# A change to a kernel

A Trainium2 kernel in raw Bass. Each change is traced through the code before it is run; then its result is given, and at the end why.

## The inputs

From the reference program:

~~~python
D_MODEL = 1024
BATCH = 1
SEQ = 512
DEPTH = 1
CTX_LEN = 256
GRID_W = 64
EPS = 1e-6
DN_HEADS = 8
DN_DK = 128
DN_DV = 128
DN_QK = DN_HEADS * DN_DK
DN_V = DN_HEADS * DN_DV
DN_CONV = 3
DN_CHUNK = 64
ATTN_HEADS = 8
ATTN_KV_HEADS = 2
ATTN_GROUP = ATTN_HEADS // ATTN_KV_HEADS
ATTN_DH = 128
ATTN_Q = ATTN_HEADS * ATTN_DH
ATTN_KV = ATTN_KV_HEADS * ATTN_DH
Q_BLOCK = 128
ROPE_THETA = 10000.0
ROPE_FREQS = ATTN_DH // 4
FFN_HIDDEN = 2816
FFN_RES_WEIGHT = 0.5
N_MOD = 9
IN_SIZES = (2 * DN_QK + DN_V, DN_V, 4 * DN_HEADS, ATTN_Q, 2 * ATTN_KV, 2 * D_MODEL)
IN_W = 2 * DN_QK + DN_V + DN_V + 4 * DN_HEADS + ATTN_Q + 2 * ATTN_KV + 2 * D_MODEL
kernel_name = 'hybrid_deltanet_gqa_macaron_prefix_block'
_drawn_inputs = setup_inputs
def setup_inputs(seed: int = 0) -> dict:
    key = jax.random.key(seed)
    ks = jax.random.split(key, 28)
    f32 = jnp.float32
    def nrm(i, shape, std):
        return std * jax.random.normal(ks[i], shape, f32)
    def gain(i, shape):
        return 1.0 + 0.1 * jax.random.normal(ks[i], shape, f32)
    dt = jnp.exp(jax.random.uniform(ks[15], (DEPTH, 2, DN_HEADS), f32, math.log(1e-3), math.log(1e-1)))
    return {
        'x': nrm(0, (BATCH, SEQ, D_MODEL), 1.0),
        'c': nrm(1, (BATCH, D_MODEL), 1.0),
        'ctx': nrm(2, (BATCH, CTX_LEN, D_MODEL), 1.0),
        'c_ctx': nrm(3, (D_MODEL,), 1.0),
        'w_mod': nrm(4, (DEPTH, D_MODEL, N_MOD * D_MODEL), 0.5 * D_MODEL ** -0.5),
        'b_mod': nrm(5, (DEPTH, N_MOD * D_MODEL), 0.01),
        'ffn1_pre': gain(6, (DEPTH, D_MODEL)),
        'ffn1_post': gain(7, (DEPTH, D_MODEL)),
        'ffn1_w_gu': nrm(8, (DEPTH, D_MODEL, 2 * FFN_HIDDEN), D_MODEL ** -0.5),
        'ffn1_w_down': nrm(9, (DEPTH, FFN_HIDDEN, D_MODEL), FFN_HIDDEN ** -0.5),
        'mix_pre': gain(10, (DEPTH, D_MODEL)),
        'mix_post': gain(11, (DEPTH, D_MODEL)),
        'w_in': nrm(12, (DEPTH, D_MODEL, IN_W), D_MODEL ** -0.5),
        'dn_conv': nrm(13, (DEPTH, DN_CONV, 2 * DN_QK + DN_V), DN_CONV ** -0.5),
        'dn_a_log': jnp.log(jax.random.uniform(ks[14], (DEPTH, 2, DN_HEADS), f32, 1.0, 16.0)),
        'dn_dt_bias': dt + jnp.log(-jnp.expm1(-dt)),
        'dn_out_norm': gain(16, (DEPTH, DN_DV)),
        'w_dn_out': nrm(17, (DEPTH, DN_V, D_MODEL), DN_V ** -0.5),
        'attn_q_norm': gain(18, (DEPTH, ATTN_DH)),
        'attn_k_norm': gain(19, (DEPTH, ATTN_DH)),
        'w_attn_out': nrm(20, (DEPTH, ATTN_Q, D_MODEL), ATTN_Q ** -0.5),
        'w_out': nrm(21, (DEPTH, D_MODEL, D_MODEL), D_MODEL ** -0.5),
        'ffn2_pre': gain(22, (DEPTH, D_MODEL)),
        'ffn2_post': gain(23, (DEPTH, D_MODEL)),
        'ffn2_w_gu': nrm(24, (DEPTH, D_MODEL, 2 * FFN_HIDDEN), D_MODEL ** -0.5),
        'ffn2_w_down': nrm(25, (DEPTH, FFN_HIDDEN, D_MODEL), FFN_HIDDEN ** -0.5),
    }
def setup_inputs(seed=0):
    import zlib
    import numpy as np
    out = dict(_drawn_inputs(seed))
    spreads = {}
    factors = {'b_mod': 3.823,
     'ffn1_post': 3.426,
     'attn_q_norm': 8.0,
     'attn_k_norm': 8.0,
     'ffn2_pre': 2.87,
     'ffn2_post': 3.91,
     'dn_out_norm': 3.493}
    for name, (base, spread) in spreads.items():
        noise = np.random.default_rng([zlib.crc32(name.encode()), seed]).standard_normal(out[name].shape)
        drawn = base * np.exp(spread * noise) if base else spread * noise
        out[name] = jnp.asarray(drawn.astype(out[name].dtype))
    for name, factor in factors.items():
        out[name] = (out[name] * factor).astype(out[name].dtype)
    return out
~~~

## The kernel

This version passes the check below. Parts that the changes do not touch are left out, as marked.

~~~python
import numpy as np
import concourse.bass as bass
from concourse import mybir
from concourse.alu_op_type import AluOpType as ALU
from contextlib import ExitStack
ACT = mybir.ActivationFunctionType
AX = mybir.AxisListType
F32 = mybir.dt.float32
F32R = mybir.dt.float32r
BF16 = mybir.dt.bfloat16
I32 = mybir.dt.int32
P = 128
D = 1024
KT = D // P
CTX, SEQ = 256, 512
T = CTX + SEQ
NC_CTX, NC_X = CTX // P, SEQ // P
NCH = NC_CTX + NC_X
EPS = 1e-6
H = 8
HKV = 2
DH = 128
HID = 2816 // P
FCH = [8, 8, 6]
RING = 4
N_FFN = 2 * HID + 3 * KT
B_FFN1 = 0
B_QKV = B_FFN1 + N_FFN
N_ITEM = HKV + H
# ... lines 30 to 42 left out
LEVELS = 7
LOG_SET, SILU_SET, SIGMOID_SET = "natural_log_exp_and_others", "silu_and_others", "sigmoid_and_others"
TRB = (4, 5, 7)
# ... lines 46 to 50 left out
G_CONV, G_BETA, G_GC, G_BEG, G_KD, G_DCY = 0, 9, 21, 33, 45, 57
NG = 69
class Blk:
    def __init__(self, base, it, j):
        at = base + j
        self.n = at + it * 4
        self.raw = at % RING
        self.pair = at % 2
        self.turn = at // 2 + it * 2
        self.load = at // RING + it
        self.base, self.it, self.j = base, it, j
    def ahead(self, d):
        return Blk(self.base, self.it, self.j + d)
def build(nc, W, WMOD, XT, VEC, CONV, CA, CB, OUT, XS, GR):
    ctx = ExitStack()
    with ctx:
        base0 = 16512
        def at(name, kb, shape, dt=F32):
            return nc.alloc_sbuf_tensor_at(name, [P] + shape, dt, offset=base0 + int(kb * 1024))
# ... lines 70 to 83 left out
        cb = at("cb", 87.5, [14 * P + 2 * SEQ])
        w_mod = at("w_mod", 87.5, [2, KT, P])
# ... lines 86 to 92 stand in the diff
        g_hi = at("g_hi", 124, [8, T], F32R)
        g_lo = at("g_lo", 148, [8, T], F32R)
# ... lines 95 to 131 left out
        bg = at("bg", 196, [NCH, 48])
        bgt = at("bgt", 197.25, [3, 96])
        o_dn = at("o_dn", 116, [H, SEQ])
        g_row = at("g_row", 94, [2, NCH, P])
# ... lines 136 to 143 stand in the diff
        d_os = at("d_os", 162, [SEQ])
        d_kd = at("d_kd", 168, [2, NCH, P])
        d_rs = at("d_rs", 168, [SEQ + T])
        d_at = at("d_at", 174, [2, NC_X, P])
        d_qd = at("d_qd", 178, [2, NC_X, P])
        d_ktok = at("d_ktok", 182, [NCH, P])
        d_vtok = at("d_vtok", 185, [NCH, P])
# ... lines 151 to 154 left out
        d_st = at("d_st", 202.25, [2, P])
        d_rhs = at("d_rhs", 203.25, [2, P])
# ... lines 157 to 163 stand in the diff
        odn_hi = at("odn_hi", 164, [H, SEQ], F32R)
        odn_lo = at("odn_lo", 180, [H, SEQ], F32R)
# ... lines 166 to 174 left out
        ps = ctx.enter_context(nc.psum_tensor("ps", [P, 8, 512], F32))
        S = {}
        def s(name):
            if name not in S:
                S[name] = sem(name)
            return S[name]
# ... lines 181 to 251 left out
        def _(g):
# ... lines 253 to 269 left out
            g.dma_start(cb[:], CB).then_inc(s("cb_loaded"), 16)
# ... lines 271 to 273 left out
            def rows_load(h):
                g.dma_start(g_row[:].rearrange("p d c n -> p (d c n)"),
                            GR[bass.ds(h, 1)].rearrange("b r n -> b (r n)").to_broadcast([P, 2 * NCH * P])).then_inc(s("d_row"), 16)
            def swap_halves(i):
                g.wait_ge(s("at_nrm"), i + 1)
                if i >= 2:
                    g.wait_ge(s("at_rot"), i - 1)
# ... lines 281 to 284 left out
            g.wait_ge(s("ba_rowc"), 1)
            g.dma_start(GR.rearrange("h r n -> r h n"), g_out[0:96, :]).then_inc(s("rows_stored"), 16)
            for i in range(6, N_ITEM):
                swap_halves(i)
            g.wait_ge(s("rows_stored"), 16)
            g.wait_ge(s("at_rot"), N_ITEM)
            rows_load(0)
# ... lines 292 to 299 stand in the diff
                g.wait_ge(s("d_e1"), h * 2 + 2)
                g.tensor_tensor(d_t[:, 1], d_t[:, 1], bc(hn[:, G_BETA + 6:G_BETA + 12]), ALU.mult).then_inc(s("d_eb1"), 1)
# ... lines 302 to 305 left out
                def level(lv):
                    g.tensor_tensor(d_s[lv % 2][:], d_l[:, 0], off_mask[:, lv, :].unsqueeze(1).to_broadcast([P, NCH, P]),
                                    ALU.mult).then_inc(s("lvl"), 1)
                g.wait_ge(s("t_set"), h * 3 + 3)
                level(1)
                level(2)
                for lv in range(3, LEVELS):
# ... lines 313 to 320 left out
                    if lv == 5:
                        g.wait_ge(s("d_tokc"), h * 2 + 2)
# ... lines 323 to 326 left out
                    g.wait_ge(s("sv_q"), h * 18 + 3 * (lv - 2))
                    level(lv)
                g.wait_ge(s("lvl"), h * 6 + 6)
                g.tensor_tensor(d_l[:, 0], d_vtok[:], bc(hc[:, G_BETA:G_BETA + 6]), ALU.mult).then_inc(s("d_vb"), 1)
# ... lines 331 to 337 left out
        def _(a):
            zero, one, eps, eps_q = (small[:, i:i + 1] for i in range(4))
            def split(b):
                a.wait_ge(w_loaded[b.raw], (b.load + 1) * 16)
                a.activation(w_hi[:, b.pair], raw[:, b.raw], ACT.Copy).then_inc(s("w_hi"), 1)
            def step(b):
                a.wait_ge(s("gemm_done"), b.n + 1)
                if not (isinstance(b.n, int) and b.n + 2 >= NBLK):
                    split(b.ahead(2))
# ... lines 347 to 363 left out
            def rstd(r, lo):
# ... lines 365 to 373 left out
                a.activation(n_rs[:, lo:T], n_rs[:, lo:T], ACT.Exp, scale=-0.5).then_inc(s("rstd"), 1)
            def mod_row(k):
# ... lines 376 to 378 left out
                a.activation(m0_row[0:2, k % 2, :], ps[0:2, 6 + k % 2, 0:2 * P], ACT.Copy).then_inc(s("mod_rowc"), 1)
            def pre_norm(r, p, lo):
# ... lines 381 to 386 left out
                for k in range(KT):
# ... lines 388 to 399 left out
                    a.activation(h_hi[:, k, lo:T], n_t2[:, k % 2, lo:T], ACT.Copy).then_inc(s("h_rounded"), 1)
            def ffn(i, b0, seg_list, peel_last):
                lo = seg_list[0][0]
                for kind, b, n, c, hid in ffn_parts(b0):
                    lastpart = peel_last and kind == "down" and c == 2
                    def up(it):
                        for j in range(4):
# ... lines 407 to 410 left out
                            else:
                                a.wait_ge(psum_read[blk.pair], blk.turn + 2)
                                p_ = it * 2 + j // 2
                                a.activation(cols(g_hi, g2_hi, i, bass.ds(p_, 1), lo, T), gt[:, lo:T], ACT.Copy).then_inc(s("g_rounded"), 1)
# ... lines 415 to 453 left out
            def item_rstd(i):
                w = item_width(i)
                a.wait_ge(s("at_ss"), i + 1)
                if w == T:
                    a.activation(i_rs[i % 2][:, 0:CTX], ps[:, 4, 0:CTX], ACT.Ln, bias=eps, scale=1.0 / DH)
                    a.activation(i_rs[i % 2][:, CTX:T], ps[:, 5, 0:SEQ], ACT.Ln, bias=eps, scale=1.0 / DH).then_inc(s("at_ln"), 1)
# ... lines 460 to 463 left out
                a.activation(i_rs[i % 2][:, 0:w], i_rs[i % 2][:, 0:w], ACT.Exp, scale=-0.5).then_inc(s("at_rs"), 1)
            def item_hi(i):
                if i == HKV:
                    a.wait_ge(s("x_spilled"), 16)
                a.wait_ge(s("at_sum"), i + 1)
                if i < HKV:
                    a.activation(k_hi[:, i, 0:CTX], a_kc[:, i], ACT.Copy)
                    a.activation(k_hi[:, i, CTX:T], a_t1[:], ACT.Copy).then_inc(s("at_hi"), 1)
                else:
                    a.activation(q_hi[:, i - HKV], a_t1[:], ACT.Copy).then_inc(s("at_hi"), 1)
            def gates_take():
# ... lines 475 to 477 left out
                a.activation(bt[0:16, 0, :], ba[0:16, :], ACT.Exp, scale=-1.0).then_inc(s("ba_e"), 1)
                a.activation(small[32:48, 8:9], vec[32:48, V_ALOG:V_ALOG + 1], ACT.Exp).then_inc(s("ba_e"), 1)
            def gates_softplus():
                a.wait_ge(s("ba_abs"), 2)
                a.activation(bt[32:48, 0, :], bt[32:48, 0, :], ACT.Exp, scale=-1.0).then_inc(s("ba_e"), 1)
                a.wait_ge(s("ba_e"), 3)
                a.activation(bt[32:48, 0, :], bt[32:48, 0, :], ACT.Ln, bias=one[32:48]).then_inc(s("ba_e"), 1)
            def gates_exp():
                a.wait_ge(s("ba_gc"), 1)
                a.activation(bgt[:, 1, :], bgt[:, 0, :], ACT.Exp).then_inc(s("ba_x"), 1)
# ... lines 488 to 492 left out
                a.activation(bgt[:, 2, :], bgt[:, 2, :], ACT.Exp).then_inc(s("ba_x"), 1)
            for m in range(N_ITEM + 1):
# ... lines 495 to 503 left out
                if m >= 3:
                    item_hi(m - 3)
                if m == 5:
                    gates_exp()
            for j in range(HKV):
                blk = Blk(B_V, 0, j)
                if j == 0:
                    item_rstd(N_ITEM - 1)
                else:
                    item_hi(N_ITEM - 1)
                step(blk)
                read_out(blk, lambda l, h_: v_raw[j][:, l:h_], segs_all)
                if j == 0:
                    item_hi(N_ITEM - HKV)
            for j in range(HKV):
                a.wait_ge(s("at_vt"), j + 1)
                a.activation(a_v[:, :, j, :].rearrange("p (b c) n -> p b c n", b=2),
                             ps[:, 2 * j:2 * j + 2, 0:384].rearrange("p b (c n) -> p b c n", c=3), ACT.Copy).then_inc(s("at_vc"), 1)
            def evac_pt(i):
                a.wait_ge(s("at_tr"), i + 1)
                t = i % 4
                a.activation(a_pt[i // 4 % 2][:, :, P * t:P * t + P].rearrange("p (b c) n -> p b c n", b=2),
                             ps[:, 0:2, 0:384].rearrange("p b (c n) -> p b c n", c=3), ACT.Copy)\
                 .then_inc(s("at_pt"), 1)
            def out_head(n):
                a.wait_ge(s("at_pv"), n + 1)
                a.activation(o_at[:, n, :], ps[:, 2 + n % 2, 0:SEQ], ACT.Copy).then_inc(s("o_at"), 1)
            for i in range(4 * H):
                t = i % 4
                a.wait_ge(s("at_max"), i + 1)
                a.activation(a_p[:, i % 2, :].rearrange("p (b n) -> p b n", b=2),
                             ps[:, 4 + 2 * (i % 2):6 + 2 * (i % 2), 0:384],
                             ACT.Exp, bias=a_m[:, 1, t:t + 1], scale=DH ** -0.5,
                             accum_out=a_m[:, 2, t:t + 1]).then_inc(s("at_p"), 1)
                if i:
                    evac_pt(i - 1)
                if i >= 4 and t == 2:
                    out_head(i // 4 - 1)
            evac_pt(4 * H - 1)
            out_head(H - 1)
            def take(b):
                a.wait_ge(s("gemm_done"), b.n + 1)
                a.wait_ge(s("conv"), b.it * 3 + (4 if b.j == 5 else b.j))
                a.activation(d_up[:, 1:CTX + 1], bank(b, 0), ACT.Copy)
                a.activation(d_up[:, CTX + 3:T + 3], bank(b, 1), ACT.Copy).then_inc(psum_read[b.pair], 1)
            def round_attention(k0, k1):
                for k in range(k0, k1):
                    a.activation(oat_hi[:, k], o_at[:, k], ACT.Copy).then_inc(s("o_rounded"), 1)
            def take_first(b):
                a.wait_ge(s("gemm_done"), b.n + 1)
                a.wait_ge(s("conv"), b.it * 3 + 3)
                a.activation(d_up[:, CTX + 3:T + 3], bank(b, 1), ACT.Copy).then_inc(psum_read[b.pair], 1)
                split(b.ahead(2))
            def decay(h, d):
                a.wait_ge(s("d_mn"), h * 4 + (2 * d + 1))
# ... lines 559 to 565 stand in the diff
                a.activation(d_c[:, 0, CTX + 2:], d_c[:, 0, CTX + 2:], ACT.Silu).then_inc(s("d_silu"), 1)
                a.wait_ge(s("d_silu"), h * 3 + 1)
# ... lines 568 to 575 left out
            def dn_head(h, final):
# ... lines 577 to 583 left out
                a.activation(d_rs[:], d_rs[:], ACT.Exp, scale=-0.5).then_inc(s("d_rstd"), 1)
                split(b[2].ahead(2))
                a.wait_ge(s("d_row"), h * 16 + 16)
                for d in range(2):
                    a.activation(d_qd[:, d], g_row[:, d, NC_CTX:], ACT.Exp).then_inc(s("d_qe"), 1)
# ... lines 589 to 595 left out
                a.activation(d_ktok[:, 0:3].rearrange("p c n -> p (c n)"), ps[:, 2, 0:384], ACT.Copy)
                a.activation(d_ktok[:, 3:6].rearrange("p c n -> p (c n)"), ps[:, 7, 0:384], ACT.Copy).then_inc(s("d_tokc"), 1)
# ... lines 598 to 608 stand in the diff
                    x = a.activation(d_l[:, 1, c], d_vtok[:, c], ACT.Identity, scale=hc[:, G_BETA + 6 + c:G_BETA + 7 + c])
                    if c == NCH - 1:
                        x.then_inc(s("d_vb"), 1)
# ... lines 612 to 619 stand in the diff
                        (decay if i % 2 == 0 else decay_out)(h + 1, (i - 6) // 6)
                for t in range(NCH):
                    for d in range(2):
                        a.wait_ge(s("sc_t"), h * 12 + 2 * t + d + 1)
                        a.activation(d_vn[:, d, t % 2], ps[:, 4 + d, P:2 * P], ACT.Copy, scale=-1.0 if t else 1.0).then_inc(s("sc_n"), 1)
# ... lines 625 to 634 left out
                a.activation(d_os[:], ps[:, 7, :], ACT.Ln, bias=eps, scale=1.0 / DH).then_inc(s("d_ln"), 1)
                a.wait_ge(s("d_ln"), h * 2 + 2)
                a.activation(d_os[:], d_os[:], ACT.Exp, scale=-0.5).then_inc(s("od_rstd"), 1)
# ... lines 638 to 640 left out
            a.activation(d_up[:, CTX + 3:T + 3], bank(first[0], 1), ACT.Copy).then_inc(psum_read[first[0].pair], 1)
# ... lines 642 to 652 left out
            def merged(it):
                a.wait_ge(s("merged"), it + 1)
                a.activation(m_hi[:, bass.ds(it, 1), :].rearrange("p a n -> p (a n)"), m_b[:], ACT.Copy).then_inc(s("m_rounded"), 1)
# ... lines 656 to 661 left out
            for k in range(H):
                a.activation(odn_hi[:, k], o_dn[:, k], ACT.Copy).then_inc(s("o_rounded"), 1)
# ... lines 664 to 694 left out
        def _(v):
# ... lines 696 to 699 left out
            def step(b):
                if not (isinstance(b.n, int) and b.n + 2 >= NBLK):
                    split(b.ahead(2))
# ... lines 703 to 780 left out
            def ffn(i, b0, seg_list, peel_last, mod_from=None):
                lo = seg_list[0][0]
                u0 = mod_from
                pairs = i * HID
                ys = 2 * KT * i
                for kind, b, n, c, hid in ffn_parts(b0):
                    lastpart = peel_last and kind == "down" and c == 2
                    def up(it, b=b, c=c, hid=hid, u0=u0):
                        for j in range(4):
# ... lines 790 to 792 left out
                            else:
                                v.wait_ge(s("gemm_done"), blk.n + 1)
                                v.wait_ge(psum_read[1 - blk.pair], blk.ahead(-1).turn + 2)
                                v.wait_ge(s("g_ready"), it * 2 + (pairs + hid + j // 2 + 1))
# ... lines 797 to 801 left out
                                v.wait_ge(s("g_rounded"), it * 2 + (pairs + hid + j // 2 + 1))
# ... lines 803 to 842 left out
            v.tensor_scalar(small[:, 16:24], vec[:, V_BMOD + KT:V_BMOD + 2 * KT], 1.0, None, ALU.add).then_inc(s("bias1"), 1)
            for j in range(KT // 2):
# ... lines 845 to 847 left out
                v.tensor_tensor(n_sq[:, j % 2], n_each[:, 2 * j % 4], n_each[:, 2 * j % 4 + 1], ALU.add).then_inc(s("sq_pair"), 1)
# ... lines 849 to 881 left out
            for k in range(KT):
                v.wait_ge(s("mod_mm"), k + 1)
                v.tensor_scalar(mod[:, k, :], ps[:, 4 + k % 2, 0:2], vec[:, V_BMOD + k:V_BMOD + k + 1], None, ALU.add)
                v.scalar_tensor_tensor(drv[:, 0, k, :], ps[:, 4 + k % 2, 2:4], small[:, 16 + k:17 + k],
                                       vec[:, V_PRE1 + k:V_PRE1 + k + 1].to_broadcast([P, 2]), ALU.add, ALU.mult).then_inc(s("mod_out"), 1)
# ... lines 887 to 907 left out
            def item_rotate(i):
                if i == HKV:
                    v.wait_ge(s("x_spilled"), 16)
                if i:
                    v.wait_ge(s("at_rot"), i)
                    v.wait_ge(s("at_hi"), i)
                v.wait_ge(s("at_nrm"), i + 1)
                v.tensor_tensor(a_t1[:], i_n[i % 2][:], rope_c, ALU.mult)
                v.wait_ge(s("at_swap"), 64 * (i + 1))
                v.tensor_tensor(a_t2[:], a_sw[i % 2][:], rope_s, ALU.mult).then_inc(s("at_t2"), 1)
                v.wait_ge(s("at_t2"), i + 1)
                v.tensor_tensor(a_t1[:], a_t1[:], a_t2[:], ALU.add).then_inc(s("at_sum"), 1)
            def item_low(i):
                v.wait_ge(s("at_hi"), i + 1)
                if i < HKV:
                    v.tensor_tensor(k_lo[:, i, 0:CTX], a_kc[:, i], k_hi[:, i, 0:CTX].bitcast(F32), ALU.subtract)
                    v.tensor_tensor(k_lo[:, i, CTX:T], a_t1[:], k_hi[:, i, CTX:T].bitcast(F32), ALU.subtract)\
                     .then_inc(s("at_rot"), 1)
                else:
                    v.tensor_tensor(q_lo[:, i - HKV], a_t1[:], q_hi[:, i - HKV].bitcast(F32), ALU.subtract)\
                     .then_inc(s("at_rot"), 1)
            def gates_abs():
# ... lines 930 to 932 left out
                v.tensor_scalar(ba[32:48, :], ba[32:48, :], vec[32:48, V_DT:V_DT + 1], None, ALU.add).then_inc(s("ba_abs"), 1)
# ... lines 934 to 965 left out
            def gates_tables():
# ... lines 967 to 971 left out
                v.wait_ge(s("ba_x"), 4)
                for d in range(2):
                    last = v.tensor_copy(gall[:, :, G_KD + 6 * d:G_KD + 6 * d + 6], hc_of(bgt[:, 2], d))
                last.then_inc(s("gall"), 1)
            for m in range(N_ITEM + 3):
                if m < N_ITEM + 2:
                    step(Blk(B_QKV, 0, m))
                if m == 0:
                    gates_abs()
                if m == 1:
                    gates_softplus()
                if m == 4:
                    gates_tokens()
                if m == 5:
                    gates_sums()
                if m >= 3:
                    item_rotate(m - 3)
                if 2 <= m < N_ITEM + 2:
                    item_norm(m - 2)
                if m >= 3:
                    item_low(m - 3)
                if m == 6:
                    gates_tables()
                if m == N_ITEM + 2:
                    step(Blk(B_QKV, 0, m))
                if m == 8:
                    v.wait_ge(s("ba_row"), 1)
                    v.tensor_copy(g_out[0:96, :], ps[0:96, 6, 0:P]).then_inc(s("ba_rowc"), 1)
            def normalise(i):
# ... lines 1001 to 1006 left out
            for i in range(4 * H):
# ... lines 1008 to 1012 left out
                v.tensor_scalar(a_m[:, 1, t:t + 1], a_m[:, 0, t:t + 1], -DH ** -0.5, None, ALU.mult)\
                 .then_inc(s("at_max"), 1)
                if i:
                    normalise(i - 1)
            normalise(4 * H - 1)
            def bc(x):
                return x.unsqueeze(2).to_broadcast([P, x.shape[1], P])
            v.wait_ge(s("gall"), 1)
            v.wait_ge(s("conv_loaded"), 16)
# ... lines 1022 to 1026 left out
            def tables_next(h):
                v.tensor_copy(hn[:], gall[:, bass.ds(h, 1), :].rearrange("p a n -> p (a n)")).then_inc(s("hc"), 1)
                v.wait_ge(s("hc"), h * 2 + 1)
            def tables(h):
                v.tensor_copy(hc[:], hn[:]).then_inc(s("hc"), 1)
# ... lines 1032 to 1036 left out
            def conv_tap(h, j, i):
# ... lines 1038 to 1045 left out
                v.scalar_tensor_tensor(c, d_up[:, lo + i:lo + i + n], tap, c, ALU.mult, ALU.add)\
                 .then_inc(s("tap" if i == 1 else "conv"), 1)
            def decay_diff(h, d):
                if d == 0:
# ... lines 1050 to 1062 stand in the diff
                b = [Blk(B_DN, h, j) for j in range(4)]
                conv(h, 2, b[2])
# ... lines 1065 to 1068 left out
                step(b[2])
                v.wait_ge(s("d_e1"), h * 2 + 1)
                v.tensor_tensor(d_t[:, 0], d_t[:, 0], bc(hc[:, G_BETA:G_BETA + 6]), ALU.mult).then_inc(s("d_eb0"), 1)
# ... lines 1072 to 1074 left out
                v.copy_predicated(d_t[:, 0], tri_le.bitcast(I32).unsqueeze(1).to_broadcast([P, NCH, P]), d_t[:, 1])\
# ... lines 1076 to 1078 left out
                v.tensor_tensor(d_l[:, 0].rearrange("p (b c) n -> p b (c n)", b=2),
                                d_t[:, 0].rearrange("p (b c) n -> p b (c n)", b=2), ps[:, 4:6, 0:384], ALU.mult)\
# ... lines 1081 to 1087 stand in the diff
                    v.tensor_tensor(x, x, ident.unsqueeze(1).to_broadcast([P, 2, P]), ALU.add).then_inc(s("t_set"), 1)
# ... lines 1089 to 1100 stand in the diff
                if not final:
                    tables_next(h + 1)
                for i in range(18):
                    masked(i)
                    if i == 7:
                        step(b[3])
# ... lines 1107 to 1113 left out
                        decay_max(i // 12)
# ... lines 1115 to 1121 stand in the diff
                    step(Blk(B_DN, h, 4))
                    v.wait_ge(s("d_qd"), h * 2 + 2)
                def residual(t):
                    for d in range(2):
                        c = ORDER[d][t]
                        v.wait_ge(s("sc_x"), h * 10 + 2 * (t - 1) + d + 1)
                        v.scalar_tensor_tensor(d_rhs[:, d], ps[:, 4 + d, 0:P], hc[:, G_BEG + 6 * d + c:G_BEG + 6 * d + c + 1],
                                               d_l[:, d, c], ALU.mult, ALU.subtract).then_inc(s("sc_v"), 1)
                def new_state(t):
                    for d in range(2):
# ... lines 1132 to 1135 left out
                        else:
                            v.scalar_tensor_tensor(d_st[:, d], d_st[:, d], hc[:, G_DCY + 6 * d + c:G_DCY + 6 * d + c + 1],
                                                   ps[:, 4 + d, 2 * P:3 * P], ALU.mult, ALU.add).then_inc(s("sc_st"), 1)
# ... lines 1139 to 1154 left out
                if final:
                    split_attention(0, 6)
                    step(Blk(B_MERGE, 0, 0))
# ... lines 1158 to 1160 left out
                v.wait_ge(s("od_v"), h + 1)
                v.tensor_tensor(o_dn[:, bass.ds(h, 1), :].rearrange("p a n -> p (a n)"), d_o[:], d_z[:], ALU.mult)\
# ... lines 1163 to 1169 stand in the diff
                decay_min(0, d)
                decay_max(d)
            conv(0, 0, Blk(B_DN, 0, 0))
            conv(0, 1, Blk(B_DN, 0, 1))
            step(Blk(B_DN, 0, 1))
# ... lines 1175 to 1182 left out
            def merged(it):
                v.wait_ge(psum_read[Blk(B_MERGE, it, 3).pair], Blk(B_MERGE, it, 3).turn + 2)
                v.tensor_tensor(m_b[:], m_a[:], m_b[:], ALU.add).then_inc(s("merged"), 1)
# ... lines 1186 to 1208 left out
            def out_proj(it):
                for j in range(4):
                    step(Blk(B_OUT, it, j))
                    if not (isinstance(it, int) and it == KT // 4 - 1 and j == 3):
                        v.wait_ge(s("ysq"), it * 4 + (KT + j + 1))
                        v.wait_ge(s("ysq_used"), it * 4 + (8 + j + 2))
                        v.tensor_tensor(y_acc[:, CTX:T], y_acc[:, CTX:T], (m_a, m_b)[j % 2][:], ALU.add).then_inc(s("ysq_used"), 1)
# ... lines 1216 to 1223 left out
        def _(pe):
            def mm(out, lhsT, rhs, start=True, stop=True):
                return pe.matmul(out, lhsT, rhs, start=start, stop=stop)
            def add(out, lhsT, rhs):
                return pe.matmul(out, lhsT, rhs, start=False, stop=True, skip_group_check=True)
# ... lines 1229 to 1296 left out
            def ffn(i, b0, seg_list, mod_from=None):
                u0 = mod_from
                pairs = i * HID
# ... lines 1300 to 1370 left out
            def item_sum(i):
# ... lines 1372 to 1374 left out
                if i < HKV:
                    mm(ps[:, 4, 0:CTX], ones, i_sq[i % 2][:, 0:CTX])
                    mm(ps[:, 5, :], ones, i_sq[i % 2][:, CTX:T]).then_inc(s("at_ss"), 1)
                else:
                    mm(ps[:, 4 + i % 2, :], ones, i_sq[i % 2][:, 0:SEQ]).then_inc(s("at_ss"), 1)
# ... lines 1380 to 1384 left out
            def gates_sums():
# ... lines 1386 to 1388 left out
                mm(ps[:, 6, 384:480], ones, bg[:, :, 32:48]).then_inc(s("ba_sum"), 1)
            def gates_rows():
                pe.wait_ge(s("ba_x"), 3)
                pe.wait_ge(s("ba_gt"), 1)
                pe.transpose(ps[0:96, 6, 0:P], bgt[:, 0, :], ident).then_inc(s("ba_row"), 1)
# ... lines 1394 to 1412 left out
            def scores(i):
                n, t = i // 4, i % 4
                if i >= 2:
                    pe.wait_ge(s("at_p"), i - 1)
                for x, (q, kk) in enumerate(((q_hi, k_hi), (q_hi, k_lo), (q_lo, k_hi))):
                    for k in range(2):
                        last = mm(ps[:, 4 + 2 * (i % 2) + k, 0:384], q[:, n, P * t:P * t + P],
                                  kk[:, n // 4, 384 * k:384 * k + 384], x == 0, x == 2)
                last.then_inc(s("at_s"), 1)
            def weigh(i):
# ... lines 1423 to 1426 left out
                for c in range(NCH):
                    last = mm(ps[:, 2 + n % 2, P * t:P * t + P], a_v[:, c, n // 4], a_pt[n % 2][:, c, P * t:P * t + P],
                              c == 0, c == NCH - 1)
                if t == 3:
                    last.then_inc(s("at_pv"), 1)
            pe.wait_ge(s("at_rot"), HKV + 1)
            pe.wait_ge(s("at_ln"), N_ITEM)
            scores(0)
            v_tokens(0)
            v_tokens(1)
            pe.wait_ge(s("ba_rowc"), 1)
            pe.wait_ge(s("at_rot"), N_ITEM)
            scores(1)
            for i in range(4 * H):
                if i + 2 < 4 * H:
                    scores(i + 2)
                pe.wait_ge(s("at_pn"), i + 1)
                if i:
                    pe.wait_ge(s("at_pt"), i)
                if i == 0:
                    pe.wait_ge(s("at_vc"), HKV)
                for c in range(NCH):
                    last = pe.transpose(ps[:, c // 3, P * (c % 3):P * (c % 3) + P],
                                        a_p[:, i % 2, P * c:P * c + P], ident)
# ... lines 1451 to 1460 left out
            def dn_head(h, final):
# ... lines 1462 to 1465 left out
                mm(ps[:, 6, :], ones, d_sq[:, SEQ + CTX:]).then_inc(s("d_ss"), 1)
# ... lines 1467 to 1481 left out
                for c in range(NC_X):
                    last = mm(ps[:, 6, P * c:P * c + P], d_c[:, 1, off[c + NC_CTX]:off[c + NC_CTX] + P],
                               d_c[:, 0, off[c + NC_CTX]:off[c + NC_CTX] + P])
                last.then_inc(s("d_kq"), 1)
# ... lines 1486 to 1506 stand in the diff
                    if i == 1 and not final:
                        pe.wait_ge(psum_read[nx.pair], nx.turn + 2)
                    if gr == 0:
# ... lines 1510 to 1525 stand in the diff
                    if i:
# ... lines 1527 to 1544 left out
                def from_keys(t):
                    for d in range(2):
                        c = ORDER[d][t]
                        pe.wait_ge(s("sc_st"), h * 10 + 2 * (t - 1) + d + 1)
                        mm(ps[:, 4 + d, 0:P], d_c[:, 1, off[c]:off[c] + P], d_st[:, d]).then_inc(s("sc_x"), 1)
                def solve(t):
                    for d in range(2):
# ... lines 1552 to 1554 left out
                        mm(ps[:, 4 + d, P:2 * P], d_w[:, c // 2, 2 * d + c % 2], d_rhs[:, d] if t else d_l[:, d, c]).then_inc(s("sc_t"), 1)
                def to_state(t):
                    for d in range(2):
                        pe.wait_ge(s("sc_n"), h * 12 + 2 * t + d + 1)
                        mm(ps[:, 4 + d, 2 * P:3 * P], d_kd[:, d, ORDER[d][t]], d_vn[:, d, t % 2]).then_inc(s("sc_s"), 1)
# ... lines 1560 to 1580 left out
                for t in range(1, NCH):
# ... lines 1582 to 1595 left out
                    fill(3 if t < NCH - 3 else 5)
                out_values(NCH - 1)
                if final:
                    merge_gemm(0, 0)
                piece(Blk(B_DN, h, 6), next_value, 3 * KT)
                pe.wait_ge(s("od_sq"), h + 1)
# ... lines 1602 to 1608 stand in the diff
            with pe.Fori(0, H - 1, 1) as h:
                dn_head(h, False)
# ... lines 1611 to 1626 left out
ORDER = [list(range(NCH)), list(range(NC_CTX))[::-1] + list(range(NC_CTX, NCH))[::-1]]
def _constants():
    i = np.arange(P)
    eye = np.eye(P, dtype=np.float32)
    swap = np.zeros((P, P), np.float32)
    swap[i ^ 32, i] = 1.0
# ... lines 1633 to 1645 stand in the diff
    ang = pos[:, None, :] * inv[None, :, None]
    cos = np.cos(ang, dtype=np.float32)
    sin = np.sin(ang, dtype=np.float32)
    c = np.stack([cos, cos], 1).reshape(P, SEQ)
    s_ = np.stack([-sin, sin], 1).reshape(P, SEQ)
    cb = np.concatenate([masks.reshape(P, -1), c, s_], 1)
    return np.ascontiguousarray(ca), np.ascontiguousarray(cb, dtype=np.float32)
# ... lines 1653 to 1666 left out
def layout(i):
# ... lines 1668 to 1688 left out
    ca, cb = _constants()
# ... lines 1690 to 1703 left out
~~~

## The check

Each version is built for the chip and then run in the instruction-level simulator with its race detector on. The run must end, and the outputs must be finite and agree with the reference within bounds. A version can fail by a data race, a semaphore race, a deadlock, NaN or inf, wrong values, a read of memory that it has not written, or a refusal by the build. The simulator fills memory that was never written with NaN and refuses most reads of bytes that still belong to an earlier tile. The race detector takes semaphore waits and drains, with what follows from them, as order. Queue order serves between TensorE's matmuls and transposes, except in the row-tile case below; on another engine it does not order a compute instruction's write after an earlier compute instruction's read, whatever the distance. It also counts as data races, when nothing orders them, two engines on one PSUM bank and 32-partition quadrant, reads included; two matmuls from different row tiles of one tiling mode into one bank and quadrant; and two Pool instructions in which different Q7 cores both read or both write the same 16 partitions, the cores being counted from each operand's start partition. A wait on an engine's compute instruction covers its earlier compute instructions. Most reads of SBUF or PSUM bytes last written under another tensor's name are refused, padding included.

## Change 1, to the kernel above

~~~diff
--- before.py
+++ after.py
@@ -86,7 +86,8 @@
         ident, ones, tri_le, tri_ge, swap = (ca[:, i, :] for i in range(5))
         tri2 = ca[:, 2:4, :]
         masks = cb[:, 0:14 * P].rearrange("p (d l m) -> p d l m", d=2, l=LEVELS)
-        off_mask, tri_mask = masks[:, 0], masks[:, 1]
+        off_mask = masks[:, 0]
+        tri_pair = at("tri_pair", 87.5 + LEVELS / 2, [LEVELS - 1, 2, P], BF16)
         rope_c = cb[:, 14 * P:14 * P + SEQ]
         rope_s = cb[:, 14 * P + SEQ:14 * P + 2 * SEQ]
         X = at("X", 100, [KT, T])
@@ -136,8 +137,9 @@
         g_out = at("g_out", 198.5, [P])
         d_l = at("d_l", 132, [2, NCH, P])
         d_t = at("d_t", 138, [2, NCH, P])
-        d_r = at("d_r", 144, [2, NCH, P])
-        d_q = at("d_q", 150, [2, NCH, P])
+        d_r = at("d_r", 144, [2, NC_X, P])
+        d_qu = at("d_qu", 148, [2, 4, P])
+        d_x = at("d_x", 153, [NCH, P])
         d_s = [at(f"d_s{i}", 156 + 3 * i, [NCH, P]) for i in range(2)]
         d_w = at("d_w", 162, [3, 4, P])
         d_vn = at("d_vn", 150, [2, 2, P])
@@ -157,7 +159,6 @@
         d_o = at("d_o", 204.25, [SEQ])
         hc = at("hc", 206.25, [NG])
         hn = at("hn", 207.5, [NG])
-        zeros = at("zeros", 206.75, [P], BF16)
         no_tri = at("no_tri", 207, [2, P], BF16)
         oat_hi = at("oat_hi", 132, [H, SEQ], F32R)
         oat_lo = at("oat_lo", 148, [H, SEQ], F32R)
@@ -292,8 +293,7 @@
             g.wait_ge(s("cb_loaded"), 16)
             g.wait_ge(s("o_at"), H + 1)
             g.memset(d_up[:], 0.0).then_inc(s("d_up0"), 1)
-            g.memset(zeros[:], 0.0)
-            g.tensor_scalar(no_tri[:], tri2, -1.0, -30000.0, ALU.add, ALU.mult).then_inc(s("zeros"), 1)
+            g.tensor_scalar(no_tri[:], tri2, -1.0, -30000.0, ALU.add, ALU.mult).then_inc(s("no_tri"), 1)
             def bc(x):
                 return x.unsqueeze(2).to_broadcast([P, x.shape[1], P])
             def head(h, final):
@@ -559,7 +559,7 @@
                 a.activation(d_t[:, d], d_t[:, d], ACT.Exp).then_inc(s("d_e1"), 1)
             def decay_out(h, d):
                 a.wait_ge(s("d_mn"), h * 4 + (2 * d + 2))
-                a.activation(d_r[:, d, 0:NC_X], d_r[:, d, 0:NC_X], ACT.Exp, scale=-1.0).then_inc(s("d_e2"), 1)
+                a.activation(d_r[:, d], d_r[:, d], ACT.Exp, scale=-1.0).then_inc(s("d_e2"), 1)
             def activate(h, ahead):
                 a.preload_act_table_set(SILU_SET)
                 a.wait_ge(s("conv"), h * 3 + 1)
@@ -598,11 +598,6 @@
                 split(b[3].ahead(2))
                 a.wait_ge(s("d_tok"), h * 2 + 2)
                 a.activation(d_vtok[:].rearrange("p (b c) n -> p b (c n)", b=2), ps[:, 0:2, 0:384], ACT.Copy).then_inc(s("d_tokc"), 1)
-                a.wait_ge(s("t_open"), h + 1)
-                for gr in range(3):
-                    a.wait_ge(s("t_set"), h * 3 + gr + 1)
-                    a.activation(ps[:, TRB[gr], 0:2 * P], d_q[:, 1, 2 * gr:2 * gr + 2].rearrange("p c n -> p (c n)"),
-                                 ACT.Copy).then_inc(s("t_ps"), 1)
                 if not final:
                     take_first(Blk(B_DN, h, 4))
                 def scaled(c):
@@ -612,8 +607,7 @@
                 a.wait_ge(s("d_tokc"), h * 2 + 2)
                 for i in range(18):
                     a.wait_ge(s("sv_q"), h * 18 + (i + 1))
-                    a.activation(d_q[:, 0, 2 * (i % 3):2 * (i % 3) + 2].rearrange("p c n -> p (c n)"), ps[:, 2 + i % 2, 0:2 * P],
-                                 ACT.Copy).then_inc(s("sv_qc"), 1)
+                    a.activation(d_qu[:, i % 2].rearrange("p c n -> p (c n)"), ps[:, 2 + i % 2, :], ACT.Copy).then_inc(s("sv_qc"), 1)
                     if i < NCH:
                         scaled(i)
                     if not final and i in (6, 7, 12, 13):
@@ -1050,13 +1044,13 @@
                     v.wait_ge(s("d_row"), h * 16 + 16)
                 else:
                     v.wait_ge(s("d_mn"), h * 4 + 2)
-                v.tensor_tensor(d_q[:, 1], hn[:, G_GC + 6 * d:G_GC + 6 * d + 6].unsqueeze(2).to_broadcast([P, NCH, P]),
+                v.tensor_tensor(d_x[:], hn[:, G_GC + 6 * d:G_GC + 6 * d + 6].unsqueeze(2).to_broadcast([P, NCH, P]),
                                 g_row[:, d], ALU.subtract).then_inc(s("d_diff"), 1)
             def decay_min(h, d):
                 v.wait_ge(s("d_diff"), h * 2 + (d + 1))
-                v.tensor_scalar(d_t[:, d], d_q[:, 1], 0.0, None, ALU.min).then_inc(s("d_mn"), 1)
+                v.tensor_scalar(d_t[:, d], d_x[:], 0.0, None, ALU.min).then_inc(s("d_mn"), 1)
             def decay_max(d):
-                v.scalar_tensor_tensor(d_r[:, d, 0:NC_X], d_q[:, 1, NC_CTX:], 0.0,
+                v.scalar_tensor_tensor(d_r[:, d], d_x[:, NC_CTX:], 0.0,
                                        no_tri[:, d, :].unsqueeze(1).to_broadcast([P, NC_X, P]), ALU.max, ALU.add)\
                  .then_inc(s("d_mn"), 1)
             def dn_head(h, final):
@@ -1081,7 +1075,7 @@
                  .then_inc(s("d_l"), 1)
                 v.wait_ge(s("d_l"), h + 1)
                 for gr in range(3):
-                    x = d_q[:, 1, 2 * gr:2 * gr + 2]
+                    x = d_x[:, 2 * gr:2 * gr + 2]
                     v.tensor_tensor(x, d_l[:, 0, 2 * gr:2 * gr + 2], off_mask[:, 0, :].unsqueeze(1).to_broadcast([P, 2, P]),
                                     ALU.mult).then_inc(s("t_off"), 1)
                     v.wait_ge(s("t_off"), h * 3 + gr + 1)
@@ -1089,12 +1083,13 @@
                 def masked(i):
                     lv, gr = i // 3 + 1, i % 3
                     v.wait_ge(s("sv_t"), h * 21 + (i + 1))
-                    v.tensor_tensor(d_w[:, gr], ps[:, TRB[gr], :].rearrange("p (c n) -> p c n", c=4),
-                                    tri_mask[:, lv - 1, :].unsqueeze(1).to_broadcast([P, 4, P]), ALU.mult).then_inc(s("sv_w"), 1)
+                    v.tensor_tensor(d_w[:, gr].rearrange("p (m c) n -> p m c n", m=2),
+                                    ps[:, TRB[gr], 0:2 * P].rearrange("p (c n) -> p c n", c=2).unsqueeze(1).to_broadcast([P, 2, 2, P]),
+                                    tri_pair[:, lv - 1].unsqueeze(2).to_broadcast([P, 2, 2, P]), ALU.mult).then_inc(s("sv_w"), 1)
                 def attn_mul(d):
                     v.wait_ge(s("d_kq"), h + 1)
                     v.wait_ge(s("d_e2"), h * 2 + (d + 1))
-                    v.tensor_tensor(d_at[:, d].rearrange("p c n -> p (c n)"), d_r[:, d, 0:NC_X].rearrange("p c n -> p (c n)"),
+                    v.tensor_tensor(d_at[:, d].rearrange("p c n -> p (c n)"), d_r[:, d].rearrange("p c n -> p (c n)"),
                                     ps[:, 6, :], ALU.mult).then_inc(s("d_am"), 1)
                 attn_mul(0)
                 attn_mul(1)
@@ -1115,7 +1110,7 @@
                 for gr in range(3):
                     v.wait_ge(s("sv_t"), h * 21 + 18 + gr + 1)
                     v.tensor_tensor(d_w[:, gr].rearrange("p (d c) n -> p d c n", d=2),
-                                    ps[:, TRB[gr], 2 * P:].rearrange("p (c n) -> p c n", c=2).unsqueeze(1).to_broadcast([P, 2, 2, P]),
+                                    ps[:, TRB[gr], 0:2 * P].rearrange("p (c n) -> p c n", c=2).unsqueeze(1).to_broadcast([P, 2, 2, P]),
                                     tri2.unsqueeze(2).to_broadcast([P, 2, 2, P]), ALU.mult).then_inc(s("sv_r"), 1)
                 if not final:
                     v.wait_ge(psum_read[Blk(B_DN, h, 4).pair], Blk(B_DN, h, 4).turn + 2)
@@ -1163,7 +1158,7 @@
                  .then_inc(s("head_done"), 1)
             tables_next(0)
             tables(0)
-            v.wait_ge(s("zeros"), 1)
+            v.wait_ge(s("no_tri"), 1)
             step(Blk(B_DN, 0, 0))
             for d in range(2):
                 decay_diff(0, d)
@@ -1486,21 +1481,14 @@
                 pe.wait_ge(psum_read[b[3].pair], b[3].turn + 2)
                 pe.wait_ge(s("d_silu"), h * 3 + 3)
                 tokens(1)
-                pe.wait_ge(s("d_l"), h + 1)
-                pe.wait_ge(s("d_tokc"), h * 2 + 1)
-                for gr in range(3):
-                    last = mm(ps[:, TRB[gr], 0:2 * P], zeros[:], no_tri[:].rearrange("p d n -> p (d n)"))
-                last.then_inc(s("t_open"), 1)
                 if not final:
                     dn_gemm(h, 4)
                 nx = Blk(B_DN, h, 4)
                 pe.wait_ge(s("d_tokc"), h * 2 + 2)
                 for gr in range(3):
-                    tr = ps[:, TRB[gr], :]
-                    pe.wait_ge(s("t_ps"), h * 3 + gr + 1)
-                    for i in range(2):
-                        last = pe.matmul(tr[:, P * (2 + i):P * (3 + i)], d_q[:, 1, 2 * gr + i], ident, start=False, stop=True,
-                                         is_transpose=True, skip_group_check=True)
+                    pe.wait_ge(s("t_set"), h * 3 + gr + 1)
+                    for k in range(2):
+                        last = pe.transpose(ps[:, TRB[gr], P * k:P * k + P], d_x[:, 2 * gr + k], ident)
                     last.then_inc(s("sv_t"), 1)
                 def mid(i):
                     lv, gr = i // 3 + 1, i % 3
@@ -1510,16 +1498,15 @@
                         pe.wait_ge(s("lvl"), h * 6 + lv)
                     pe.wait_ge(s("sv_w"), h * 18 + (i + 1))
                     for k in range(2):
-                        last = mm(ps[:, 2 + i % 2, P * k:P * k + P], d_s[lv % 2][:, 2 * gr + k], d_w[:, gr, 2 + k])
+                        mm(ps[:, 2 + i % 2, P * k:P * k + P], d_s[lv % 2][:, 2 * gr + k], d_w[:, gr, 2 + k])
+                    for k in range(2):
+                        last = pe.transpose(ps[:, 2 + i % 2, P * (2 + k):P * (3 + k)], d_w[:, gr, k], ident)
                     last.then_inc(s("sv_q"), 1)
                 def grow(i):
-                    lv, gr = i // 3 + 1, i % 3
+                    gr = i % 3
                     pe.wait_ge(s("sv_qc"), h * 18 + (i + 1))
                     for k in range(2):
-                        q_, w_ = d_q[:, 0, 2 * gr + k], d_w[:, gr, k]
-                        last = add(ps[:, TRB[gr], P * (2 + k):P * (3 + k)], w_, q_)
-                        if lv < LEVELS - 1:
-                            last = add(ps[:, TRB[gr], P * k:P * k + P], q_, w_)
+                        last = add(ps[:, TRB[gr], P * k:P * k + P], d_qu[:, i % 2, 2 + k], d_qu[:, i % 2, k])
                     last.then_inc(s("sv_t"), 1)
                 for i in range(18):
                     mid(i)
@@ -1602,7 +1589,6 @@
                 mm(ps[:, 7, :], ones, d_os[:]).then_inc(s("od_ss"), 1)
                 piece(Blk(B_DN, h, 6), next_value, 3 * KT)
                 pe.wait_ge(s("od_copy"), h + 1)
-            pe.wait_ge(s("zeros"), 1)
             dn_gemm(0, 0)
             dn_gemm(0, 1)
             dn_gemm(0, 2)
@@ -1633,13 +1619,17 @@
     lower = i[:, None] >= i[None, :]
     ca = np.stack([eye, np.ones((P, P), np.float32), lower.T.astype(np.float32), lower.astype(np.float32), swap], 1)
     masks = np.zeros((P, 2, LEVELS, P), np.float32)
+    pairs = np.zeros((P, LEVELS - 1, 2, P), np.uint16)
     for l in range(LEVELS):
         b = 1 << l
         m = (i[:, None] // (2 * b) == i[None, :] // (2 * b)) & (i[:, None] // b % 2 == 1) & (i[None, :] // b % 2 == 0)
         masks[:, 0, l] = -1.0 * (m | m.T)
         if l:
             even = i[:, None] // b % 2 == 0
-            masks[:, 1, l - 1] = (i[:, None] // b == i[None, :] // b) & np.where(even, lower, lower.T)
+            same = i[:, None] // b == i[None, :] // b
+            pairs[:, l - 1, 0] = np.where(same & np.where(even, lower.T, lower), 0x3F80, 0)
+            pairs[:, l - 1, 1] = np.where(same & np.where(even, lower, lower.T), 0x3F80, 0)
+    masks[:, 1, 0:LEVELS - 1] = pairs.reshape(P, -1).view(np.float32).reshape(P, LEVELS - 1, P)
     nf = DH // 4
     inv = (np.float32(10000.0) ** (-np.arange(nf, dtype=np.float32) / np.float32(nf))).astype(np.float32)
     pos = np.stack([np.repeat(np.arange(SEQ // 64), 64), np.tile(np.arange(64), SEQ // 64)]).astype(np.float32)
~~~

### Trace

1. Hunks in the diff's order.
 - `tri_pair`: new BF16 tensor at 87.5 + 3.5 = 91 KB; `tri_mask` goes.
 - `d_r` shrinks to `[2, NC_X, P]`; `d_q` splits into `d_qu` at 148 and `d_x` at 153.
 - `zeros` goes, and semaphore `zeros` becomes `no_tri`.
 - `decay_out` uses the whole of `d_r[:, d]`.
 - ACT loses the `t_open`/`t_ps` copies into `TRB` banks 4, 5, 7.
 - ACT's `sv_qc` copy takes a full bank into `d_qu[:, i % 2]`.
 - DVE's decay helpers and `t_set` use `d_x`.
 - `masked` reads half a bank and `tri_pair`; `sv_r` reads columns 0:256.
 - DVE waits `no_tri`.
 - PE loses the opening matmuls and uses `pe.transpose` into columns 0:256.
 - `mid` adds two transposes; `grow` does two adds.
 - PE loses its `zeros` wait.
 - Constants: the second mask half holds packed bf16 pairs.

2. Extents. `d_r` is 2·4·128·4 = 4096 B, 144 to 148. `d_qu` is 2·4·128·4 = 4096 B, 148 to 152. `d_x` is 6·128·4 = 3072 B, 153 to 156. `d_s0` starts at 156. `d_vn` at 150 takes 2 KiB, 150 to 152, over the second `d_qu` slot. The three new extents fit without touching each other.

3. Does `d_vn` clobber `d_qu` slot 1? Slot 1 is written on odd i, last at i = 17, and read by `grow(17)`, which increments `sv_t`. DVE's `sv_r` multiplies wait `h * 21 + 18 + gr + 1`, so for gr = 2 they wait for h·21+21, the increment of `grow(17)`. ACT's write to `d_vn` waits `sc_t`, which comes from `solve`, a matmul on the `d_w` those multiplies write; `solve`'s wait lines are left out. Every use of `d_w` as an operand follows `sv_r` by data. No printed line opens a race here.

4. Two slots of `d_qu`: may ACT overwrite slot 0 at i = 2 while `grow(0)` reads it? ACT waits `sv_q` of h·18+3, from `mid(2)`. `mid(2)` waits `sv_w` 3 and goes to bank 2, already read by ACT for i = 0. Lines between `mid` and `grow` in the PE loop are left out, so the issue order `grow(0)` before `mid(2)` is not printed. `if i:` inside the loop suggests a trailing `grow(i - 1)`, in which case `mid(2)` follows `grow(0)`, and matmuls complete in program order by the Trainium skill's TensorE page. Left there; it does not carry the verdict.

5. Counts. `sv_t` per head: 3 transposes' increments plus 18 from `grow` gives 21, matching `h * 21`. `t_set` per head: 3, and PE waits h·3+1 to h·3+3. `sv_q` and `sv_qc`: 18 each. `no_tri` reaches 1, and DVE waits 1. No wait loses its increment, so no deadlock shows.

6. Removed waits on PE: `d_l` h+1 and `d_tokc` h·2+1. The later `d_tokc` h·2+2 covers ACT's earlier reads of bank 7. `t_set` follows DVE's own wait on `d_l` h+1, so DVE's read of banks 4 and 5 is over before the transposes. Those go.

7. Accumulation in the `TRB` banks. For gr = 0, `pe.transpose` writes bank 4 columns 0:128, then columns 128:256. The old code avoided a bank-clearing start here: one zero matmul opened the bank, and its transposes carried `start=False`. If `pe.transpose` starts a group by default, the second call clears the bits of the whole 2 KiB bank, as the Trainium skill's PSUM page says of `first_mm` on all quadrants written. The bits of columns 0:128 are then clear. `grow(0)` for k = 0 uses `add`, `start=False`, and overwrites those columns in place of adding the update to the transpose. Level 1 of the first block of each pair would lose its base. The default of `pe.transpose` is not printed, so this is a strong suspicion of finite wrong values, seen only at the output.

8. `mid`'s bank 2 + i % 2: each matmul and transpose writes its own 128 columns and nothing accumulates, so clearing bits there has no effect on values. The bank holds 4·128 = 512 fp32, exactly one bank, and ACT reads it after `sv_q`. Closed.

9. `masked` operands. Output `d_w[:, gr]` is [P, 2, 2, P] fp32 in SBUF; in0 is PSUM with one broadcast dimension; in1 is BF16 SBUF `[P, 2, 2, P]` broadcast over c. Only one tensor input is in PSUM, which is legal, and the shapes agree.

10. Who writes `tri_pair`? It covers 6·2·128·2 = 3072 B, 91 to 94 KB. `cb` starts at 87.5; its first mask half takes 7·128·4 = 3584 B, so the second half starts at 91 exactly. The packed bytes in `masks[:, 1, 0:LEVELS - 1]` are 6·512 = 3072 B, so bit patterns and positions are right: `pairs.reshape(P, -1).view(np.float32)` gives 768 words per partition.

11. Under which name do they arrive? The only load is `g.dma_start(cb[:], CB).then_inc(s("cb_loaded"), 16)`, whose destination is tensor `cb`. `tri_pair` comes from its own `at("tri_pair", ...)`, that is, `alloc_sbuf_tensor_at` with a separate name, not a slice or bitcast of `cb`. The diff contains one read of `tri_pair`, in `masked`, and no write. Lines left out are unchanged and cannot use a name that the change introduces. Neighbouring views such as `off_mask` and `rope_c` are slices of `cb`, so they read under the writer's name.

12. First trip: h = 0, i = 0, lv = 1, gr = 0. DVE waits `sv_t` ≥ 1, then reads `tri_pair[:, 0]`, 512 B at 91 KB, whose last writer is `cb`. The check refuses most reads of bytes last written under another tensor's name. This happens on every schedule, inside the first head.

13. Ranking: the refused read in step 12 is certain and stops the run at head 0's first `masked`. The bit-clearing of step 7 would show only in finished values. Step 4's order rests on unprinted lines. The forecast is a refused read of bytes belonging to another tensor.

Verdict before the run: it reads memory that it has not written, or goes out of bounds (chance of passing: 5 in 100).

### Result

The version read memory that it had not written, or went out of bounds.

~~~text
RuntimeError: Attempt to read data for sbuf tensor tri_pair_63 (id: 20) accessed memory that's potentially conflicting with
  - cb_61 (line 69, 
~~~

## Trying a fix

Steps 10 to 12 found it: the message's `tri_pair_63` is the new tensor at 91 KB, `cb_61` the loaded one; its tail is cut. The mask must be a bf16 view of `cb`. Step 7's slip needs mending too: the second transpose should carry `start=False`, assuming the default starts a group.

~~~diff
--- before.py
+++ after.py
@@ -88,5 +88,5 @@
         masks = cb[:, 0:14 * P].rearrange("p (d l m) -> p d l m", d=2, l=LEVELS)
         off_mask = masks[:, 0]
-        tri_pair = at("tri_pair", 87.5 + LEVELS / 2, [LEVELS - 1, 2, P], BF16)
+        tri_pair = cb[:, LEVELS * P:(2 * LEVELS - 1) * P].bitcast(BF16).rearrange("p (l m n) -> p l m n", l=LEVELS - 1, m=2)
         rope_c = cb[:, 14 * P:14 * P + SEQ]
         rope_s = cb[:, 14 * P + SEQ:14 * P + 2 * SEQ]
@@ -1489,5 +1489,6 @@
                     pe.wait_ge(s("t_set"), h * 3 + gr + 1)
                     for k in range(2):
-                        last = pe.transpose(ps[:, TRB[gr], P * k:P * k + P], d_x[:, 2 * gr + k], ident)
+                        last = pe.matmul(ps[:, TRB[gr], P * k:P * k + P], d_x[:, 2 * gr + k], ident, start=k == 0, stop=True,
+                                         is_transpose=True, skip_group_check=True)
                     last.then_inc(s("sv_t"), 1)
                 def mid(i):
~~~

The view covers words 7·128 to 13·128 of `cb`, 91 to 94 KB, ending where `g_row` begins, and is read under the name that loaded it. It becomes 1536 bf16 elements, or 6·2·128, provided `bitcast` scales the last dimension; the printed uses keep the element size, so that is the main risk. The first transpose clears the bank's bits and the second overwrites its own clear columns, so both bases survive for `grow`. Chance of passing: 80 in 100.

The patched version passed the check.

The run confirms that `bitcast` rescales the last dimension and that this build, with both hunks, passes; it was not run on a chip. The first hunk reads `tri_pair` through `cb`, at the same bytes and with the same layout, so for the naming fault it only quiets the check and leaves what the read fetches unchanged. The second, resting on an unprinted default of `pe.transpose`, was not tested alone, so its need is unproven. No part of the change and no overlap is given up.

## Why change 1 failed

The deciding rule is the check's: most reads of bytes last written under another tensor's name are refused, as this one was. Before the change `tri_mask` was a slice of `cb`, the tensor that the load writes, so the names agreed.

On a chip this read would find the packed constants that `_constants` put there, so for this fault only the checker objects. No run tested the separate `pe.transpose` doubt on its own.

The trace in hindsight. The forecast was right. One sentence of step 3 is too wide: "Every use of `d_w` as an operand follows `sv_r` by data" leaves out `mid`, whose `d_w` operands follow `sv_w`. Its data route is also too short, since the first `solve` takes only `d_w[:, 0]` (`ORDER` starts with c = 0 and c = 1), whose `sv_r` multiply waits for h·21+19, the increment of `grow(15)`; what puts `grow(17)` before the write to `d_vn` has to be the PE's order or a left-out wait. Step 11 decided the case, and step 12 gave the first read; both hold.

Step 7 rested on the unprinted default of `pe.transpose`. The failing run does not settle it, since the read stopped that run first. The patched version issues the transposes with `start=k == 0`, so the second leaves the first one's bits alone whatever the default is. Its pass does not show that the old line was wrong.

Steps 3 and 4 leaned on left-out lines, the wait in `solve` and the order of `grow` after `mid`, and said so. The failing run leaves both untested; the patched version keeps those lines and passed, race detector included.

To carry over. When a change reads loaded data through a new operand, check that the operand is a slice or bitcast of the tensor the DMA writes, since this check goes by name as well as bytes. A second allocation over the same bytes does not break this rule when its bytes are written under its own name before they are read.
